# A change to a kernel

A Trainium2 kernel in raw Bass. Each change is traced through the code before it is run; then its result is given, and at the end why.

## The inputs

From the reference program:

~~~python
D_MODEL = 1024
BATCH = 1
SEQ = 1024
DEPTH = 2
DEC_BATCH = 8
DEC_SEQ = 8
PAST_LEN = 1024
PAGE_SIZE = 128
HEAD_DIM = 64
BLK = 128
DILATED = ((128, 1), (512, 4), (2048, 16))
N_DIL = len(DILATED)
H_A = D_MODEL // (2 * HEAD_DIM)
D_A = H_A * HEAD_DIM
QKV_A = N_DIL * 3 * D_A
D_B = D_MODEL // 2
GROUP_CH = 16
G_B = D_B // GROUP_CH
N_STATE = 64
H_C = D_MODEL // HEAD_DIM
KV_C = H_C // 4
WIN_C = 128
D_FF = 4 * D_MODEL
D_PLE = 256
N_AB = (DEPTH + 1) // 2
N_C = DEPTH // 2
RMS_EPS = 1e-6
NEG_INF = -1e30
kernel_name = 'hybrid_dilated_s5_sinkswa_decoder_step'
~~~

The reference program's inputs, by name, type and shape:

~~~text
x_prompt: float32 [1, 1024, 1024]
x_sample: float32 [8, 8, 1024]
cache_a1_kv: float32 [1, 8, 2, 128, 8, 64]
cache_a2_kv: float32 [1, 8, 2, 512, 8, 64]
cache_a3_kv: float32 [1, 8, 2, 1024, 8, 64]
state_b_re: float32 [1, 8, 32, 64]
state_b_im: float32 [1, 8, 32, 64]
cache_c_kv: float32 [1, 8, 2, 128, 4, 64]
p_prompt: float32 [2, 1, 1024, 256]
p_sample: float32 [2, 8, 8, 256]
w_in_ab: float32 [1, 1024, 5120]
w_out_ab: float32 [1, 1024, 1024]
ssm_a_re: float32 [1, 32, 64]
ssm_a_im: float32 [1, 32, 64]
ssm_log_dt: float32 [1, 32]
ssm_b_re: float32 [1, 32, 64, 16]
ssm_b_im: float32 [1, 32, 64, 16]
ssm_c_re: float32 [1, 32, 16, 64]
ssm_c_im: float32 [1, 32, 16, 64]
ssm_d: float32 [1, 512]
w_glu: float32 [1, 512, 512]
b_glu: float32 [1, 512]
w_in_c: float32 [1, 1024, 1536]
sinks_c: float32 [1, 16]
w_out_c: float32 [1, 1024, 1024]
g_pre_mix: float32 [2, 1024]
g_post_mix: float32 [2, 1024]
g_pre_ffn: float32 [2, 1024]
g_post_ffn: float32 [2, 1024]
g_ple: float32 [2, 1024]
w_ff1: float32 [2, 1024, 4096]
w_ff2: float32 [2, 4096, 1024]
w_ple: float32 [2, 256, 1024]
w_ple_gate: float32 [2, 1024, 1024]
~~~

## The kernel

This version passes the check below. Parts that the changes do not touch are left out, as marked.

~~~python
from contextlib import ExitStack, contextmanager
import concourse.bass as bass
from concourse import mybir
from concourse.alu_op_type import AluOpType as ALU
F32 = mybir.dt.float32
F32R = mybir.dt.float32r
ACT = mybir.ActivationFunctionType
AX = mybir.AxisListType.X
P = 128
D_MODEL = 1024
KC = D_MODEL // P
HEAD_DIM = 64
# ... lines 13 to 15 left out
NB, NS = 8, 8
SAMPLE = NB * NS
SEQ = 1024
# ... lines 19 to 23 left out
SEEN = (128, 512, 512)
# ... lines 25 to 33 left out
L_BLK, N_BLK = 8, SEQ // 8
# ... lines 35 to 52 left out
class Count:
    def __init__(self, sem):
        self.sem, self.base, self.extra = sem, 0, 0
# ... lines 56 to 58 left out
    def add(self, n=1):
        self.extra += n
        return self.at
@contextmanager
def turns(eng, n, per):
# ... lines 64 to 68 left out
    for c, k in per.items():
        assert c.extra == k, (c.sem, c.extra, k)
        c.base, c.extra = start[c] + n * k, 0
def build(nc, a):
    x_keep = nc.dram_tensor("x_keep", (P, KC, T), F32).ap()
    og = nc.dram_tensor("og", (3, SEQ, ROW), F32).ap()
    qk_keep = nc.dram_tensor("qk_keep", (P, 3, 8, SAMPLE), F32).ap()
    v_keep = nc.dram_tensor("v_keep", (SAMPLE, 3, 512), F32).ap()
    v_turn = nc.dram_tensor("v_turn", (SEQ, 512), F32).ap()
    u_turn = nc.dram_tensor("u_turn", (SAMPLE + SEQ, 512), F32).ap()
    s5_ca = nc.dram_tensor("s5_ca", (P, 2 * ST * 9 * 16), F32).ap()
# ... lines 80 to 85 stand in the diff
        def region(name, cols, *stages):
            made = []
            for stage in stages:
                with ExitStack() as s:
                    for n, c, dt in stage:
                        made.append(s.enter_context(nc.sbuf_tensor(n, [P, c], dt)))
# ... lines 92 to 96 left out
        def sem(name):
            return ctx.enter_context(nc.semaphore(name))
# ... lines 99 to 105 left out
        (_, tmp, rs, sq2, rst, side_lo, _, side_hi, q_st, sm, pr, pt, o_st, stat, vs_new, ks_new, sstat, og_in, c_w, ca_e, t_e, xt3, t_tab, h0, st_o, sx,
         ktc_sb, vc_in, cm_sb) = region(
# ... lines 108 to 112 left out
            [("vs_new", 3 * 512, F32), ("ks_new", 12 * SAMPLE, F32), ("sstat", 16, F32), ("og_in", 2 * 3 * ROW, F32), ("c_w", 128, F32)],
            [("ca_e", 2 * ST * 9 * 16, F32)],
            [("t_e", 2 * ST * N_BLK, F32), ("xt3", 1024, F32)],
            [("t_tab", 2 * ST * N_BLK, F32), ("h0", 2 * ST * NB, F32), ("st_o", 2 * ST + 2 * ST * NB, F32),
             ("sx", 4 * ST * NB, F32)],
            [("ktc_sb", 2048, F32), ("vc_in", 2048, F32), ("cm_sb", NB * SKC, F32)])
        (_, hid_hi0, hid_hi1, hid_lo0, hid_lo1, gate_hi, xd, v_sb, sc, ep, bc, bb, _, xt012, mix_in, ca, ub,
         kc_sb, vc_sb, qc_st, on_c) = region(
# ... lines 121 to 128 left out
            [("ca", 2 * ST * 9 * 16, F32), ("ub", L_BLK * 512, F32)],
            [("kc_sb", 2 * T, F32), ("vc_sb", 9 * 256, F32), ("qc_st", 2048, F32), ("on_c", 1024, F32)])
        hid_hi, hid_lo = (hid_hi0, hid_hi1), (hid_lo0, hid_lo1)
        (xa, z_hi, z_lo, sp_t, qb, qs, so, c_acc, bt, _, x12, _, bm_e, d_mat, _, b_mat,
         cs_s, cs_t, ocs, cstat) = region(
            "xa", KC * T,
            [("z_hi", 4 * T, F32R), ("z_lo", 4 * T, F32R)],
            [("sp_t", 12 * P, F32), ("qb", 768, F32), ("qs", 12 * SAMPLE, F32), ("so", 256, F32), ("c_acc", 1024, F32)],
            [("bt", 4096, F32), ("e3", 32, F32), ("x12", 2 * 2304, F32)],
            [("e4", 4128, F32), ("bm_e", 4096, F32)],
            [("d_mat", 4096, F32), ("e6", 512, F32), ("b_mat", 4096, F32)],
            [("cs_s", NB * SKC, F32), ("cs_t", 2048, F32), ("ocs", 512, F32), ("cstat", 64, F32)])
        (_, h_hi, h_lo, xd_late, ple, kt_sb0, kt_sb1, va, s_sb, sm_sb, hv, ut, rx, ys, ubs, _, zb_) = region(
# ... lines 142 to 146 left out
            [("hv", 2 * ST * S5_COLS, F32), ("ut", 32 * (N_BLK + NB), F32), ("rx", 4 * 1024, F32), ("ys", 512, F32),
             ("ubs", L_BLK * 512, F32)],
            [("e5", 12 * T, F32), ("zb", 4 * T, F32)])
        kt_sb = (kt_sb0, kt_sb1)
        psum = ctx.enter_context(nc.psum_tensor("psum", [P, 8, 512], F32))
        raw_in, hi_made, split, slot_done = sem("raw_in"), sem("hi_made"), sem("split"), sem("slot_done")
        full, free = sem("full"), (sem("free0"), sem("free1"))
        const_in = sem("const_in")
        x_half, x_in, x_out, x_made = sem("x_half"), sem("x_in"), sem("x_out"), sem("x_made")
        sq_made, sq_used, sums_read, inv_made = sem("sq_made"), sem("sq_used"), sem("sums_read"), sem("inv_made")
        tail_mm, tail_sq, tail_out, sig_made, kc_used, rst_mm = (
            sem(n) for n in ("tail_mm", "tail_sq", "tail_out", "sig_made", "kc_used", "rst_mm"))
        part_made, part_added, whole_sum = sem("part_made"), sem("part_added"), sem("whole_sum")
        scaled, hi_act, lo_made = sem("scaled"), sem("hi_act"), sem("lo_made")
        dve_own, act_own = sem("dve_own"), sem("act_own")
        q_ready, s_mm, s_masked, max_made, exp_made = (sem(n) for n in ("q_ready", "s_mm", "s_masked", "max_made", "exp_made"))
        pt_mm, pt_taken, pv_mm, o_made, o_out = (sem(n) for n in ("pt_mm", "pt_taken", "pv_mm", "o_made", "o_out"))
# ... lines 164 to 170 stand in the diff
        ssm_in, vec_act, u_out, ca_made, bt_made, bt_mm, b_evict, k_mm, k_evict, k_made, t_made, ca_parked, b_parked, k_parked, t_parked = (
            sem(n) for n in ("ssm_in", "vec_act", "u_out", "ca_made", "bt_made", "bt_mm", "b_evict", "k_mm", "k_evict",
                             "k_made", "t_made", "ca_parked", "b_parked", "k_parked", "t_parked"))
        kz_in, ub_in, bm_in, ubs_in, t_in, h0_in, d_in, ca_in, ys_out, ys_in = (
            sem(n) for n in ("kz_in", "ub_in", "bm_in", "ubs_in", "t_in", "h0_in", "d_in", "ca_in", "ys_out", "ys_in"))
        ut_mm, ut_act, ut_dve, v_mm, v_taken, ys_mm, ys_taken, hp_made, y_mm, y_taken, turn_mm, state_out = (
            sem(n) for n in ("ut_mm", "ut_act", "ut_dve", "v_mm", "v_taken", "ys_mm", "ys_taken", "hp_made", "y_mm",
                             "y_taken", "turn_mm", "state_out"))
        w_dif, w_exp, comb_made, so_made, mix_back, mix_high, mix_low = (
            sem(n) for n in ("w_dif", "w_exp", "comb_made", "so_made", "mix_back", "mix_high", "mix_low"))
        mix_out = (sem("mix_out0"), sem("mix_out1"))
        og_loaded = (sem("og_loaded0"), sem("og_loaded1"))
        def tiles(t, n):
            return t[:, :].rearrange("p (n c) -> p n c", n=n)
        XA, XD, TMP = tiles(xa, KC), tiles(xd, KC), tiles(tmp, 2)
# ... lines 186 to 195 left out
        TE, TT = (t[:, :].rearrange("p (c j b) -> p c j b", c=2, j=ST) for t in (t_e, t_tab))
        BM = b_mat[:, :].rearrange("p (c j k) -> p c j k", c=2, j=ST)
        DM = tiles(d_mat, 32)
        UB, UBS, YT = (t[:, :].rearrange("p (s f) -> p s f", s=L_BLK) for t in (ub, ubs, ub))
        UT, H0 = tiles(ut, 32), h0[:, :].rearrange("p (c j n) -> p c j n", c=2, j=ST)
        HV = hv[:, :].rearrange("p (c j n) -> p c j n", c=2, j=ST)
        V_CHUNKS = [(8 * z + j, n) for z in range(2) for j, n in ((0, 3), (3, 3), (6, 2))]
        V, VC, KCT = tiles(v_sb, 9), tiles(vc_sb, 9), tiles(kc_sb, 2)
# ... lines 204 to 208 left out
        def prompt_cols(g, i):
            if g == 0:
                return lambda x: x[:, :, bass.ds(SAMPLE + i * P, P)]
            if g == 1:
                return lambda x: x[:, :, bass.ds(SAMPLE + i[1] * 512 + i[0], P, 4)]
            return lambda x: x[:, :, bass.ds(SAMPLE + i, P, 8)]
# ... lines 215 to 222 left out
        def over_tiles(eng, g, per_tile, tile):
# ... lines 224 to 231 left out
            else:
# ... lines 233 to 236 left out
                first = 2 - g // 2
# ... lines 238 to 240 left out
        class Units:
            def __init__(self):
                self.full, self.done, self.free = Count(full), Count(slot_done), (Count(free[0]), Count(free[1]))
            def wait(self, eng, last):
                c = self.done if last else self.full
                eng.wait_ge(c.sem, c.add())
# ... lines 247 to 264 left out
        def _(sp):
            spl, stored, units = Count(split), Count(out_done), Units()
            made, oout, keeps = Count(o_made), Count(o_out), Count(kept)
            xin, xout, xm = Count(x_in), Count(x_out), Count(x_made)
            fed = [0]
            def feed(slot, first=False):
                if not first:
                    sp.wait_ge(split, spl.add())
                src = a["wall"][bass.ds(slot, 1), :, :].rearrange("a p n -> p (a n)")
                sp.dma_start(w_raw[:, :], src).then_inc(raw_in, 16)
            def feed_to(end):
                n = end - fed[0]
                if not fed[0]:
                    feed(0, first=True)
                    n, fed[0] = n - 1, 1
                if n > 0:
                    with turns(sp, n, {spl: 1}) as i:
                        feed(i + fed[0])
                fed[0] = end
            def store(dst, src):
                sp.dma_start(dst, src).then_inc(out_done, 16)
# ... lines 286 to 296 left out
            sp.dma_start(s5_k[:, :, 0:7 * 16], a["s5_zero"]).then_inc(kz_in, 16)
            feed_to(4)
            def load_keys(n, b):
                o = 0
                for g in range(3):
                    c = 4 * SEEN[g]
                    src = a["kt"][g].rearrange("n p (j r) -> n p j r", j=4)[bass.ds(n, 1), :, :, 0:SEEN[g]]
# ... lines 304 to 313 stand in the diff
                    for h in range(2):
                        src = a["v"][2].rearrange("n (i s) c -> s n i c", s=16)[2 * c + h, bass.ds(n, 1), :, :]
                        sp.dma_start(vb[64 * h:64 * h + 64, 512 * (5 + c):512 * (6 + c)],
                                     src.rearrange("n i c -> (n i) c")).then_inc(v_in[b], 16)
            def load_mask(z):
# ... lines 319 to 326 stand in the diff
                units.skip(4, 4)
                units.all_free(sp)
                w = min(ROWS[g], SEQ)
                if g:
                    sp.dma_start(v_turn.rearrange("(t p) c -> p t c", p=P), V[:, 0:8, :]).then_inc(v_out, 16)
                store(a["ovp"][g].rearrange("(t p) c -> p t c", p=P), V[:, 8 - w // P:8, :])
                store(a["ovs_new"][g], V[0:SAMPLE, 8, :])
                sp.dma_start(v_keep[:, g, :], V[0:SAMPLE, 8, :]).then_inc(kept, 16)
                feed_to(first + 5)
                if g:
                    sp.wait_ge(v_out, 16 * g)
                    sp.wait_ge(out_done, stored.at)
                    if g == 1:
                        for h in range(2):
                            sp.dma_start(V[:, h:8:2, :], v_turn.rearrange("(h n r) c -> h n r c", h=2, r=4)[h])\
                                .then_inc(v_turned, 16)
                    else:
                        sp.dma_start(V[:, 0:8, :], v_turn.rearrange("(n r) c -> n r c", r=8)).then_inc(v_turned, 16)
# ... lines 345 to 351 stand in the diff
                    sp.dma_start(s5_k[:, :, 7 * 16:15 * 16], bt[0:16, :].rearrange("p (g k) -> p g k", g=32)).then_inc(k_parked, 16)
# ... lines 353 to 358 stand in the diff
                store(a["okp"][g], XA[:, 4:8, PADS - w:PADS])
                store(a["oks_new"][g], XA[:, 4:8, 0:SAMPLE])
                sp.dma_start(qk_keep[:, g, :, :], XA[:, :, 0:SAMPLE]).then_inc(kept, 16)
                keeps.add(32)
                feed_to(first + 9)
                def tile(i, nk, before, after, g=g):
                    sp.wait_ge(o_made, made.add())
                    row = og[g]
                    if g == 0:
                        sp.dma_start(row[bass.ds(i * P, P), :], o_st[:, 0:ROW]).then_inc(o_out, 16)
                        oout.add(16)
                    elif g == 1:
                        dst = row.rearrange("(h n r) c -> h r n c", h=2, r=4)[i[1], bass.ds(i[0], 1), :, :]
                        sp.dma_start(dst.rearrange("r n c -> (r n) c"), o_st[:, 0:ROW]).then_inc(o_out, 16)
                        oout.add(16)
                    else:
                        dst = row.rearrange("(n r) c -> r n c", r=8)[bass.ds(i, 1), :, :]
                        sp.dma_start(dst.rearrange("r n c -> (r n) c"), o_st[:, 0:ROW]).then_inc(o_out, 16)
                        oout.add(16)
                if g < 2:
                    over_tiles(sp, g, {made: 1, oout: 16}, tile)
                else:
                    for t in range(8):
# ... lines 382 to 398 stand in the diff
                for b in range(2):
                    sp.wait_ge(ss_mm, smm.add())
                    load_keys(z * 2 + b, b)
                sp.wait_ge(ss_masked, masked.add())
                load_mask(z)
            def next_values(z):
                for b in range(2):
                    sp.wait_ge(kv_used, used.add())
                    load_values(z * 2 + b, b)
            def load_outputs(t):
                sp.dma_start(tiles(og_in, 2)[:, t % 2, :].rearrange("p (g c) -> p g c", g=3),
                             og[:, P * t:P * t + P, :].rearrange("g p c -> p g c")).then_inc(og_loaded[t % 2], 16)
            def mixed(t):
                sp.wait_ge(comb_made, t + 1)
# ... lines 413 to 418 stand in the diff
            for z in range(4):
                if z < 2:
# ... lines 421 to 448 stand in the diff
            sp.wait_ge(ys_out, 16)
            sp.dma_start(ys[0:SAMPLE, :], ys_turn.rearrange("n (s c) -> (n s) c", s=NS)).then_inc(ys_in, 16)
            sp.wait_ge(state_out, 1)
# ... lines 452 to 456 left out
            for layer in range(2):
# ... lines 458 to 466 left out
                feed_to(W_OUT[layer] + 7)
# ... lines 468 to 470 left out
                def copy_batch(n, layer=layer):
                    s = bass.ds(n, 1)
                    for g in ((2,) if layer == 0 else (0, 1)):
                        r = ROWS[g]
                        src = a["kt"][g].rearrange("n p (j r) -> n p j r", j=4)
                        store(a["oks"][g][s], src[s] if g == 2 else src[s, :, :, NS:r])
                        store(a["ovs"][g][s, 0:r - NS, :], a["v"][g][s, NS:r, :])
                    if layer == 1:
                        store(a["okc_s"][s, :, :, 0:ROWS_C - NS],
                              a["ktc"].rearrange("n p (j r) -> n p j r", j=2)[s, :, :, NS:ROWS_C])
                        store(a["ovc_s"][s, 0:ROWS_C - NS, :], a["vc"][s, NS:ROWS_C, :])
# ... lines 482 to 489 left out
                feed_to(W_PLE[layer])
# ... lines 491 to 495 left out
                if layer == 0:
# ... lines 497 to 511 left out
                    sp.dma_start(ktc_sb[:, :].rearrange("p (n c) -> p n c", n=NB), a["ktc"].rearrange("n p c -> p n c")).then_inc(sx_in, 16)
                    sp.dma_start(vc_in[:, :].rearrange("p (n c) -> p n c", n=NB), a["vc"].rearrange("n p c -> p n c")).then_inc(sx_in, 16)
                    sp.dma_start(cm_sb[:, :], a["cmask"]).then_inc(sx_in, 16)
# ... lines 515 to 522 left out
            sp.wait_ge(o_out, oout.at)
# ... lines 524 to 548 left out
        def _(pe):
# ... lines 550 to 580 left out
            def part_of_unit(slot, m, kc, c, XH, XL):
                WH, WL = halves(slot, KC)
# ... lines 583 to 622 left out
            def features(slot, XH, XL, kcs=KC, n_units=2, done=1, arriving=False, after={}, kcs_used=False):
                WH, WL = halves(slot, kcs)
                for m in range(n_units):
# ... lines 626 to 629 left out
                    for kc in range(kcs):
                        if arriving and m == 0:
                            pe.wait_ge(lo_made, lo.add())
                        for w, x in ((WH, XH), (WL, XH), (WH, XL)):
                            first, last = kc == 0 and w is WH and x is XH, kc == kcs - 1 and x is XL
# ... lines 635 to 647 left out
            def values(slot, XT=HH, XT_LO=HL, arriving=False):
                WH, WL = halves(slot, KC)
                for n, tt in enumerate(((0, 1, 2), (3, 4, 5), (6, 7), (8,))):
# ... lines 651 to 654 left out
                    def part_of(c, kc):
                        XH, XL = tokens[c](XT), tokens[c](XT_LO)
# ... lines 657 to 762 left out
            for g in range(3):
# ... lines 764 to 785 left out
                                                   CAE[rows, c, 4 * r + k, 0:8, :], start=c == 0, stop=c == 1)
                        mm.then_inc(k_mm, 1)
                slot_pairs(2, W_QKV + 6 * g + 2, HH, HL)
                u.all_free(pe)
# ... lines 790 to 796 stand in the diff
            qbm, kin, vin, ssm_, sse, stt_, spt_ = Count(qb_made), [Count(s) for s in k_in], [Count(s) for s in v_in], Count(ss_masked), Count(ss_norm), Count(st_taken), Count(spv_taken)
            som = Count(so_made)
            def pair_scores():
                for b in range(2):
# ... lines 801 to 807 left out
                for n in range(6):
                    g = n % 3
                    bank, first, width = (0, P + 64 * g, 64) if n < 3 else (g, 0, SEEN[g])
                    for b in range(2):
                        for j in range(4):
                            keys = KSN[:, 4 * g + j, :] if n < 3 else KK[g][b][:, j, :]
                            mm = pe.matmul(psum[32 * j:32 * j + 32, bank, first:first + width], QB[:, g, b, 32 * j:32 * j + 32], keys,
# ... lines 815 to 817 left out
            def pair_turned():
# ... lines 819 to 823 left out
                    pe.transpose(out, s_sb[:, o:o + P], ident[:, :])
                for g in range(3):
                    mm = pe.transpose(psum[0:64, 3, g * P:g * P + P], s_sb[:, P + 64 * g:P + 64 * g + 64], ident[:, :])
                mm.then_inc(st_mm, 1)
# ... lines 828 to 833 stand in the diff
                    for n in range(12):
                        rows = slice(0, 64 if n < 3 else P)
                        for j in range(4):
                            v = VSN[0:64, n, j * P:(j + 1) * P] if n < 3 else vb[:, n - 3, j * P:(j + 1) * P]
                            mm = pe.matmul(psum[32 * j:32 * j + 32, 6, b * P:b * P + P], PT[rows, n, 32 * j:32 * j + 32], v,
                                           start=n == 0, stop=n == 11)
                    mm.then_inc(kv_used, 1)
                pe.wait_ge(so_made, som.add())
                for b in range(2):
                    mm = pe.transpose(psum[:, 6, 256 + b * P:256 + b * P + P], so[:, b * P:b * P + P], ident[:, :])
                mm.then_inc(spv_mm, 1)
            pair_scores()
            for z in range(3):
                pair_turned()
                pair_scores()
# ... lines 849 to 863 stand in the diff
            pe.wait_ge(bm_in, 16)
# ... lines 865 to 870 stand in the diff
                    for c in range(2):
                        for h in range(2):
                            mm = pe.matmul(psum[64 * h:64 * h + 64, 2 * (i % 4) + c, j * (N_BLK + NB):(j + 1) * (N_BLK + NB)],
                                           BM[:, c, j0 + j, 64 * h:64 * h + 64], UT[:, 2 * (j0 + j) + h, :], start=True, stop=True)
                mm.then_inc(v_mm, 1)
            def block_outputs(r, bank, rows_out, cols, states):
                for k in range(4):
                    j = 4 * r + k
                    for h in range(2):
                        pe.matmul(psum[0:rows_out, bank + h, k * P:k * P + P], UT[:, 2 * j + h, cols], DM[:, 2 * j + h, :],
                                  start=True, stop=False)
                    for c in range(2):
                        for h in range(2):
                            rows = slice(64 * h, 64 * h + 64)
# ... lines 885 to 891 stand in the diff
                if r == 0:
                    pe.wait_ge(v_taken, 8)
                if r >= 2:
                    pe.wait_ge(ys_taken, 2 * (r - 1))
                block_outputs(r, 4 + 2 * (r % 2), NB, slice(N_BLK, N_BLK + NB), lambda c, j: H0[:, c, j, :]).then_inc(ys_mm, 1)
            for z in range(2):
# ... lines 898 to 909 left out
                for r in (2 * z, 2 * z + 1):
                    pe.wait_ge(y_taken, 2 * (r + 1))
                    for k in range(L_BLK):
# ... lines 913 to 930 left out
            for layer in range(2):
                if layer == 1:
# ... lines 933 to 940 left out
                    for t in range(9):
                        first = 0 if t == 8 else SAMPLE + t * P
                        mm = pe.transpose(psum[:, 6, 8 * t:8 * t + 8], rs[0:8, first:first + P], ident[0:8, 0:8])
                    mm.then_inc(rst_mm, 1)
                    slot_pairs(1, W_QC + 2, HL, HH)
                    slot_ready()
                    features(W_KC, HL, HH)
                    slot_ready()
# ... lines 949 to 955 stand in the diff
                    for n in range(NB):
                        o = (n % 2) * SKC
                        for out, keys in ((psum[:, n // 2, o:o + P], [KS[:, n, j] for j in range(2)]),
                                          (psum[:, n // 2, o + P:o + SKC], [KCT[:, j, 0:SAMPLE] for j in range(2)])):
# ... lines 960 to 1017 left out
        def _(act):
# ... lines 1019 to 1025 left out
            def log_of(dst, src):
                act.activation(dst, src, ACT.Ln, bias=param[:, C_EPS:C_EPS + 1]).then_inc(sums_read, 1)
                rd.add()
            def inverse_root(dst):
                act.wait_ge(sums_read, rd.at)
                act.activation(dst, dst, ACT.Exp, scale=-0.5).then_inc(inv_made, 1)
# ... lines 1032 to 1042 left out
            parts, wholes, squr = Count(part_added), Count(whole_sum), Count(sq_used)
            def high(dst, src, ready, n):
                act.wait_ge(ready, n)
                act.activation(dst, src, ACT.Copy).then_inc(hi_act, 1)
# ... lines 1047 to 1050 left out
            def take(dst, m, last, func=ACT.Copy, **kw):
                u.wait(act, last)
                act.activation(chunked(dst), UNIT[m % 2], func, **kw).then_inc(free[m % 2], 1)
# ... lines 1054 to 1058 left out
            def take_values(buf, cols):
                for n, (t, k) in enumerate(((0, 3), (3, 3), (6, 2), (8, 1))):
# ... lines 1061 to 1063 left out
                    act.activation(buf[rows, t:t + k, cols], psum[rows, 3 * s:3 * s + k, 0:256], ACT.Copy).then_inc(free[s], 1)
                    u.free[s].add()
            def attend(g, heads):
# ... lines 1067 to 1076 left out
                def tile(i, nk, before, after):
# ... lines 1078 to 1089 left out
                    def turned_out(k, nk):
# ... lines 1091 to 1093 left out
                        act.activation(pt[:, o:o + 512].rearrange("p (h c) -> p h c", h=2)[:, :, 0:nk * P],
                                       psum[:, 2 + k % 2, :].rearrange("p (h c) -> p h c", h=2)[:, :, 0:nk * P],
                                       ACT.Copy).then_inc(pt_taken, 1)
# ... lines 1097 to 1143 left out
            for k in range(2):
                take_values(V, slice(256 * k, 256 * k + 256))
            act.wait_ge(lo_made, lo.at)
            for g in range(3):
# ... lines 1148 to 1150 left out
                else:
                    act.wait_ge(u_out, 32)
                for k in range(2):
                    take_values(V, slice(256 * k, 256 * k + 256))
                if g == 0:
                    for r in range(8):
                        act.wait_ge(bt_mm, r + 1)
                        act.activation(bm_e[:, 512 * r:512 * r + 512], psum[:, 6 + r % 2, :], ACT.Copy).then_inc(b_evict, 1)
                    act.wait_ge(b_parked, 16)
                    act.wait_ge(k_parked, 16)
# ... lines 1161 to 1165 left out
            smx, stm, kvu = Count(ss_max), Count(st_mm), Count(kv_used)
# ... lines 1167 to 1170 left out
            def pair_probs_turned():
                act.wait_ge(st_mm, stm.add())
                act.wait_ge(kv_used, kvu.at)
                act.activation(PT[0:64, 0:3, :], psum[0:64, 3, 0:384].rearrange("p (g c) -> p g c", g=3), ACT.Copy)
                act.activation(PT[:, 3:11, :], psum[:, 4:6, :].rearrange("p b (n c) -> p (b n) c", c=P), ACT.Copy)
                act.activation(PT[:, 11, :], psum[:, 3, 384:512], ACT.Copy).then_inc(st_taken, 1)
            pair_exp()
            for z in range(4):
# ... lines 1179 to 1189 stand in the diff
            act.wait_ge(ut_mm, 9)
            act.activation(UT[:, :, N_BLK:], psum[:, 4, 0:32 * NB].rearrange("p (g b) -> p g b", g=32), ACT.Copy).then_inc(ut_act, 1)
            act.wait_ge(zeroed, 2)
            for i, (j0, n) in enumerate(V_CHUNKS):
                act.wait_ge(v_mm, i + 1)
                for c in range(2):
                    act.activation(HV[:, c, j0:j0 + n, 1:], psum[:, 2 * (i % 4) + c, 0:n * (N_BLK + NB)].rearrange("p (j b) -> p j b", j=n),
                                   ACT.Copy).then_inc(v_taken, 1)
            def groups(t, r, h):
                return t[:, :, r * P:(r + 1) * P].rearrange("p s (k h c) -> p h k s c", k=4, h=2)[:, h]
            for r in range(4):
                act.wait_ge(ys_mm, r + 1)
                for h in range(2):
                    act.activation(groups(UBS, r, h)[0:NB], psum[0:NB, 4 + 2 * (r % 2) + h, :].rearrange("p (k s c) -> p k s c", k=4, s=NS),
                                   ACT.Copy).then_inc(ys_taken, 1)
            for z in range(2):
                for r in (2 * z, 2 * z + 1):
                    act.wait_ge(y_mm, r + 1)
                    for h in range(2):
                        act.activation(groups(YT, r, h), psum[:, 2 * r + h, :].rearrange("p (k s c) -> p k s c", k=4, s=L_BLK),
                                       ACT.Copy).then_inc(y_taken, 1)
# ... lines 1211 to 1215 left out
                for r in (2 * z, 2 * z + 1):
                    act.wait_ge(turn_mm, r + 2)
                    act.activation(ZB[:, r, SAMPLE:PADS].rearrange("p (b s) -> p s b", s=L_BLK),
# ... lines 1219 to 1225 left out
            high(HH[:, 0:4, 0:SAMPLE], tiles(oas, 4), spv_taken, 4)
            lo.add()
            for m in range(4):
# ... lines 1229 to 1233 left out
                for b in range(2):
                    act.wait_ge(turned, n_turn.add())
                    act.activation(HH[:, 0:4, SAMPLE + (2 * m + b) * P:SAMPLE + (2 * m + b + 1) * P],
                                   psum[:, 6 + b, :].rearrange("p (k c) -> p k c", c=P), ACT.Copy).then_inc(mix_high, 1)
            high(HH[:, 7, :], TMP[:, 1, :], scaled, scl.add())
            lo.add(4)
            for layer in range(2):
                if layer == 1:
                    act.wait_ge(rst_mm, 1)
                    act.activation(rst[:, :], psum[:, 6, 0:72].rearrange("p (t k) -> p t k", k=8)[:, :, 0], ACT.Copy).then_inc(act_own, 1)
# ... lines 1244 to 1265 left out
                    act.activation(PTC[0:64, 8:16, :], psum[0:64, 6:8, :].rearrange("p b (n c) -> p (b n) c", c=P),
                                   ACT.Copy).then_inc(st_taken, 1)
# ... lines 1268 to 1277 left out
                def tail_taken(c):
                    kc, cols = cut(c * KC)
                    if c == 0:
                        act.wait_ge(part_added, parts.at)
# ... lines 1282 to 1296 left out
                def high_of(X, kind, i):
                    kc, cols = cut(i)
                    act.wait_ge(x_made, xm.add())
                    act.activation(X[:, kc, cols], XA[:, kc, cols], ACT.Copy, scale=G[:, layer, kind, kc:kc + 1]).then_inc(hi_act, 1)
# ... lines 1301 to 1369 left out
                for m in range(8):
# ... lines 1371 to 1374 left out
                    if layer == 0:
                        late(part_added, parts.add() - 1)
                        act.activation(sq7, XA[:, m, :], ACT.Square).then_inc(part_made, 1)
                        act.activation(HL[:, m, :], XA[:, m, :], ACT.Copy, scale=G[:, 1, 0, m:m + 1]).then_inc(hi_act, 1)
# ... lines 1379 to 1383 left out
        def _(dve):
# ... lines 1385 to 1397 left out
            def low(dst, src, high_):
                dve.wait_ge(hi_act, hi.add())
                dve.tensor_tensor(dst, src, high_.bitcast(F32), ALU.subtract).then_inc(lo_made, 1)
# ... lines 1401 to 1415 left out
            def normalise(layer, kind):
                inverse()
                first = lo.at
                for kc in range(KC + 1):
                    if kc < KC:
                        if kc >= 2:
                            dve.wait_ge(lo_made, first + kc - 1)
# ... lines 1423 to 1470 left out
            def attend(g, heads):
# ... lines 1472 to 1483 left out
                def outputs():
                    dve.wait_ge(pv_mm, n_pv.add(steps))
                    inv = stat[:, 64:64 + heads].unsqueeze(2).broadcast_to([P, heads, HEAD_DIM])
                    if heads == H_A:
                        dst, n = o_st[:, 0:512], n_out.add(16)
                    else:
                        late(turned, n_turn.at)
                        n_turn.add()
                        dst = on_c[:, :]
# ... lines 1493 to 1667 left out
            dve.wait_ge(ca_parked, 16)
# ... lines 1669 to 1677 left out
            dve.wait_ge(t_parked, 16)
            dve.memset(QST, 0.0).then_inc(zeroed, 1)
            u.skip(4, 4)
            for g in range(3):
                u.skip(2, 2, 2, 2, 4, 4)
# ... lines 1683 to 1691 stand in the diff
                for b in range(2):
                    for par in range(2):
                        rows = slice(64 * par, 64 * par + 64)
                        out = QB[rows][:, :, b, :, 16 * b + 8 * par:16 * b + 8 * par + 8]
                        ins = dve.tensor_scalar(out, QSF[rows, :, :, bass.ds(z * 16 + b * 8, 8)], HEAD_DIM ** -0.5, None, ALU.mult)
                    ins.then_inc(qb_made, 1)
                    ssm_.add()
            def pair_softmax():
                dve.wait_ge(ss_mm, ssm_.at)
                dve.wait_ge(mask_in, mi.add(16))
# ... lines 1702 to 1711 left out
            def pair_taken(z):
                dve.wait_ge(spv_mm, spv.add())
                for par in range(2):
                    rows = slice(64 * par, 64 * par + 64)
                    for b in range(2):
                        at = 16 * b + 8 * par
                        src = psum[rows, 6, 256 + b * P:256 + b * P + P].rearrange("p (j c) -> p j c", j=4)[:, :, at:at + 8]
                        ins = copy(OAS[rows, :, z * 16 + b * 8:z * 16 + b * 8 + 8], src)
                        if not (par and b):
                            step(ins)
                ins.then_inc(spv_taken, 1)
# ... lines 1723 to 1762 left out
            dve.wait_ge(t_in, 16)
# ... lines 1764 to 1786 left out
            dve.wait_ge(h0_in, 16)
# ... lines 1788 to 1817 left out
            for layer in range(2):
                if layer == 1:
# ... lines 1820 to 1840 left out
                    for j in range(2):
                        for o in range(2):
                            for par in range(2):
                                src = XA[64 * par:64 * par + 64, 4 * j + 2 * o:4 * j + 2 * o + 2, 0:SAMPLE]
# ... lines 1845 to 1863 left out
                    O = psum[:, 0:2, :].rearrange("p b (n c) -> p (b n) c", n=4)
                    for j in range(2):
                        for o in range(2):
                            for par in range(2):
                                src = O[64 * o:64 * o + 64, :, j * 64 + o * 32 + par * 8:j * 64 + o * 32 + 32]
# ... lines 1869 to 1874 left out
                    ins.then_inc(spv_taken, 1)
# ... lines 1876 to 1943 left out
def _layouts(i):
# ... lines 1945 to 2018 left out
    h0 = [states(f(k)[0].transpose(1, 2, 0)) for k in ("state_b_re", "state_b_im")]
# ... lines 2020 to 2084 left out
~~~

## The check

Each version is built for the chip and then run in the instruction-level simulator with its race detector on. The run must end, and the outputs must be finite and agree with the reference within bounds. A version can fail by a data race, a semaphore race, a deadlock, NaN or inf, wrong values, a read of memory that it has not written, or a refusal by the build. The simulator fills memory that was never written with NaN and refuses most reads of bytes that still belong to an earlier tile. The race detector takes semaphore waits and drains, with what follows from them, as order. Queue order serves between TensorE's matmuls and transposes, except in the row-tile case below; on another engine it does not order a compute instruction's write after an earlier compute instruction's read, whatever the distance. It also counts as data races, when nothing orders them, two engines on one PSUM bank and 32-partition quadrant, reads included; two matmuls from different row tiles of one tiling mode into one bank and quadrant; and two Pool instructions in which different Q7 cores both read or both write the same 16 partitions, the cores being counted from each operand's start partition. A wait on an engine's compute instruction covers its earlier compute instructions. Most reads of SBUF or PSUM bytes last written under another tensor's name are refused, padding included.

## Change 1, to the kernel above

~~~diff
--- before.py
+++ after.py
@@ -80,6 +80,7 @@
     s5_b = nc.dram_tensor("s5_b", (P, 2 * ST * P), F32).ap()
     s5_t = nc.dram_tensor("s5_t", (P, 2 * ST * N_BLK), F32).ap()
     s5_k = nc.dram_tensor("s5_k", (16, 32, 15 * 16), F32).ap()
+    s5_d = nc.dram_tensor("s5_d", (P, 32, P), F32).ap()
     mix = nc.dram_tensor("mix", (SEQ, 512), F32).ap()
     ys_turn = nc.dram_tensor("ys_turn", (NB, NS * 512), F32).ap()
     with ExitStack() as ctx:
@@ -164,7 +165,7 @@
         turned, zeroed = sem("turned"), sem("zeroed")
         ss_max, vec_arg = sem("ss_max"), sem("vec_arg")
         out_done, kept, v_out, v_turned = sem("out_done"), sem("kept"), sem("v_out"), sem("v_turned")
-        sx_in, kv_used, mask_in = sem("sx_in"), sem("kv_used"), sem("mask_in")
+        sx_in, vs_in, kv_used, mask_in, d_spread = sem("sx_in"), sem("vs_in"), sem("kv_used"), sem("mask_in"), sem("d_spread")
         k_in, v_in = (sem("k_in0"), sem("k_in1")), (sem("v_in0"), sem("v_in1"))
         qb_made, ss_mm, ss_masked, ss_exp, ss_norm = (sem(n) for n in ("qb_made", "ss_mm", "ss_masked", "ss_exp", "ss_norm"))
         st_mm, st_taken, spv_mm, spv_taken = (sem(n) for n in ("st_mm", "st_taken", "spv_mm", "spv_taken"))
@@ -304,10 +305,11 @@
                     sp.dma_start(kt_sb[b][:, o:o + c].rearrange("p (j r) -> p j r", j=4), src.rearrange("n p j r -> (n p) j r"))\
                         .then_inc(k_in[b], 16)
                     o += c
-            def load_values(n, b):
+            def load_values(n, b, parts=range(4)):
                 vb = (va, v_sb)[b]
-                sp.dma_start(vb[:, 0:512], a["v"][0][bass.ds(n, 1), :, :].rearrange("n p c -> p (n c)")).then_inc(v_in[b], 16)
-                for c in range(4):
+                if 0 in parts:
+                    sp.dma_start(vb[:, 0:512], a["v"][0][bass.ds(n, 1), :, :].rearrange("n p c -> p (n c)")).then_inc(v_in[b], 16)
+                for c in parts:
                     sp.dma_start(vb[:, 512 * (1 + c):512 * (2 + c)],
                                  a["v"][1][bass.ds(n, 1), P * c:P * c + P, :].rearrange("n p c -> p (n c)"))\
                         .then_inc(v_in[b], 16)
@@ -319,8 +321,11 @@
                 sp.dma_start(sm_sb[:, :], a["smask"][bass.ds(z, 1), :, :].rearrange("z p c -> p (z c)")).then_inc(mask_in, 16)
             units.skip(4, 4)
             units.all_free(sp)
-            sp.dma_start(u_turn[SAMPLE:SAMPLE + SEQ, :].rearrange("(t p) c -> p t c", p=P), V[:, 0:8, :]).then_inc(u_out, 16)
-            sp.dma_start(u_turn[0:SAMPLE, :], V[0:SAMPLE, 8, :]).then_inc(u_out, 16)
+            for s in range(L_BLK):
+                dst = u_turn[SAMPLE:SAMPLE + SEQ, :].rearrange("(t b s) c -> s b t c", t=8, s=L_BLK)[L_BLK - 1 - s]
+                sp.dma_start(dst, V[s:P:L_BLK, 0:8, :]).then_inc(u_out, 16)
+                dst = u_turn[0:SAMPLE, :].rearrange("(b s) c -> s b c", s=NS)[NS - 1 - s]
+                sp.dma_start(dst, V[s:SAMPLE:NS, 8, :]).then_inc(u_out, 16)
             for g in range(3):
                 first = W_QKV + 6 * g
                 feed_to(first + 4)
@@ -345,7 +350,6 @@
                 if g == 0:
                     sp.wait_ge(ca_made, 1)
                     sp.dma_start(s5_ca, ca_e[:, :]).then_inc(ca_parked, 16)
-                    feed_to(first + 6)
                     sp.wait_ge(b_evict, 8)
                     sp.dma_start(s5_b, bm_e[:, :]).then_inc(b_parked, 16)
                     sp.wait_ge(k_made, 1)
@@ -353,6 +357,16 @@
                     feed_to(first + 7)
                     sp.wait_ge(t_made, 1)
                     sp.dma_start(s5_t, t_e[:, :]).then_inc(t_parked, 16)
+                elif g == 1:
+                    sp.wait_ge(k_parked, 16)
+                    sp.wait_ge(kz_in, 16)
+                    for k in range(L_BLK):
+                        sp.dma_start(s5_d[16 * k:16 * k + 16, :, :], s5_k[:, :, 16 * k:16 * k + P]).then_inc(d_spread, 16)
+                        if k in (2, 5):
+                            feed_to(first + 6 + k // 3)
+                    sp.wait_ge(u_out, 32 * L_BLK)
+                    sp.wait_ge(t_parked, 16)
+                    sp.dma_start(ub[:, :], u_turn[SAMPLE:SAMPLE + SEQ, :].rearrange("(b s) c -> b (s c)", s=L_BLK)).then_inc(ub_in, 16)
                 units.skip(2, 2, 2, 2)
                 feed_to(first + 8)
                 units.all_free(sp)
@@ -382,17 +396,17 @@
                         tile(t, 1, None, None)
                         if t in (0, 2):
                             load_keys(t // 2, t // 2)
-                        elif t == 4:
+                        elif t == 3:
                             load_mask(0)
-                            load_values(0, 0)
+                        elif t >= 4 and t < 6:
+                            load_values(0, 0, (range(2), range(2, 4))[t - 4])
                 sp.wait_ge(out_done, stored.at)
             sp.wait_ge(kept, keeps.at)
-            sp.wait_ge(o_out, oout.at)
             sp.wait_ge(pv_mm, N_A_STEPS)
             sp.dma_start(tiles(qs, 3).rearrange("p g (j t) -> p g j t", j=4), qk_keep[:, :, 0:4, :]).then_inc(sx_in, 16)
             sp.dma_start(tiles(ks_new, 3).rearrange("p g (j t) -> p g j t", j=4),
                          qk_keep[:, :, 4:8, :]).then_inc(sx_in, 16)
-            sp.dma_start(vs_new[0:SAMPLE, :], v_keep.rearrange("t g c -> t (g c)")).then_inc(sx_in, 16)
+            sp.dma_start(vs_new[0:SAMPLE, :], v_keep.rearrange("t g c -> t (g c)")).then_inc(vs_in, 16)
             used, smm, masked = Count(kv_used), Count(ss_mm), Count(ss_masked)
             load_values(1, 1)
             def next_keys(z):
@@ -413,6 +427,7 @@
                 sp.dma_start(mix[P * t:P * t + P, :], c_acc[:, t % 2 * 512:t % 2 * 512 + 512]).then_inc(mix_out[t % 2], 16)
                 if t < 6:
                     load_outputs(t + 2)
+            sp.wait_ge(o_out, oout.at)
             load_outputs(0)
             load_outputs(1)
             next_keys(1)
@@ -421,28 +436,22 @@
                     next_keys(z + 2)
                 if z < 3:
                     next_values(z + 1)
+                else:
+                    sp.wait_ge(b_parked, 16)
+                    sp.dma_start(b_mat[:, :], s5_b).then_inc(bm_in, 16)
                 mixed(2 * z)
                 mixed(2 * z + 1)
-            sp.wait_ge(u_out, 32)
-            for parked in (ca_parked, b_parked, k_parked, t_parked):
-                sp.wait_ge(parked, 16)
-            sp.wait_ge(kz_in, 16)
-            for k in range(L_BLK):
-                src = u_turn[SAMPLE:SAMPLE + SEQ, :].rearrange("(b s) c -> s b c", s=L_BLK)[L_BLK - 1 - k]
-                sp.dma_start(UB[:, k, :], src).then_inc(ub_in, 16)
-            sp.dma_start(b_mat[:, :], s5_b).then_inc(bm_in, 16)
+            sp.wait_ge(ca_parked, 16)
             sp.wait_ge(kv_used, 8)
             sp.wait_ge(ss_norm, 4)
+            sp.dma_start(ubs[0:NB, :], u_turn[0:SAMPLE, :].rearrange("(b s) c -> b (s c)", s=NS)).then_inc(ubs_in, 16)
+            sp.dma_start(t_tab[:, :], s5_t).then_inc(t_in, 16)
+            sp.dma_start(h0[:, :], a["h0"]).then_inc(h0_in, 16)
             sp.wait_ge(spv_taken, 4)
             sp.wait_ge(mix_out[0], 64)
             sp.wait_ge(mix_out[1], 64)
-            for k in range(L_BLK):
-                src = u_turn[0:SAMPLE, :].rearrange("(n s) c -> s n c", s=NS)[NS - 1 - k]
-                sp.dma_start(UBS[0:NB, k, :], src).then_inc(ubs_in, 16)
-            sp.dma_start(t_tab[:, :], s5_t).then_inc(t_in, 16)
-            sp.dma_start(h0[:, :], a["h0"]).then_inc(h0_in, 16)
-            for k in range(L_BLK):
-                sp.dma_start(DM[16 * k:16 * k + 16, :, :], s5_k[:, :, 16 * k:16 * k + P]).then_inc(d_in, 16)
+            sp.wait_ge(d_spread, 16 * L_BLK)
+            sp.dma_start(d_mat[:, :], s5_d.rearrange("p g k -> p (g k)")).then_inc(d_in, 16)
             sp.dma_start(ca[:, :], s5_ca).then_inc(ca_in, 16)
             sp.wait_ge(ys_taken, 8)
             sp.dma_start(ys_turn, ubs[0:NB, :]).then_inc(ys_out, 16)
@@ -790,7 +799,7 @@
                 if g:
                     pe.wait_ge(v_turned, (0, 32, 48)[g])
                 attend(g, H_A, XA[:, 4:8, :], V)
-            pe.wait_ge(sx_in, 48)
+            pe.wait_ge(sx_in, 32)
             pe.wait_ge(o_made, n_o.at)
             KSN, VSN = tiles(ks_new, 12), tiles(vs_new, 3)
             QB, PT = qb[:, :].rearrange("p (g b c) -> p g b c", g=3, b=2), tiles(sp_t, 12)
@@ -828,6 +837,7 @@
                 pe.wait_ge(st_taken, stt_.at)
             def pair_outputs():
                 pe.wait_ge(spv_taken, spt_.add() - 1)
+                pe.wait_ge(vs_in, 16)
                 for b in range(2):
                     pe.wait_ge(v_in[b], vin[b].add(208))
                     vb = tiles((va, v_sb)[b], 9)
@@ -849,15 +859,14 @@
                 pair_outputs()
             pair_turned()
             pair_outputs()
-            pe.wait_ge(spv_taken, 4)
-            pe.wait_ge(ub_in, 16 * L_BLK)
+            pe.wait_ge(ub_in, 16)
             for r in range(8):
                 if r >= 4:
                     pe.wait_ge((ut_act, ut_dve)[r % 2], (r - 4) // 2 + 1)
                 for q in range(4):
                     mm = pe.transpose(psum[:, r % 4, q * P:(q + 1) * P], ub[:, bass.ds(4 * r + q, P, 32)], ident[:, :])
                 mm.then_inc(ut_mm, 1)
-            pe.wait_ge(ubs_in, 16 * L_BLK)
+            pe.wait_ge(ubs_in, 16)
             for g in range(32):
                 mm = pe.transpose(psum[:, 4, g * NB:(g + 1) * NB], ubs[0:NB, bass.ds(g, P, 32)], ident[0:NB, 0:NB])
             mm.then_inc(ut_mm, 1)
@@ -865,6 +874,8 @@
             pe.wait_ge(ut_act, 5)
             pe.wait_ge(ut_dve, 4)
             for i, (j0, n) in enumerate(V_CHUNKS):
+                if i == 3:
+                    pe.wait_ge(spv_taken, 4)
                 if i >= 4:
                     pe.wait_ge(v_taken, 2 * (i - 3))
                 for j in range(n):
@@ -885,7 +896,7 @@
                             mm = pe.matmul(psum[0:rows_out, bank + h, k * P:k * P + P], states(c, j)[rows], CA[rows, c, j, 1:9, :],
                                            start=False, stop=c == 1)
                 return mm
-            pe.wait_ge(d_in, 16 * L_BLK)
+            pe.wait_ge(d_in, 16)
             pe.wait_ge(ca_in, 16)
             pe.wait_ge(h0_in, 16)
             for r in range(4):
@@ -949,7 +960,7 @@
                     values(W_VC, HL, HH)
                     u.all_free(pe)
                     attend(0, H_C, KCT, VC)
-                    pe.wait_ge(sx_in, 48 + 48)
+                    pe.wait_ge(sx_in, 32 + 48)
                     pe.wait_ge(qb_made, 9)
                     QS = qc_st[:, :].rearrange("p (n j c) -> p n j c", n=NB, j=2)
                     KS, VS = ktc_sb[:, :].rearrange("p (n j r) -> p n j r", n=NB, j=2), tiles(vc_in, NB)
@@ -1179,11 +1190,16 @@
                 pair_probs_turned()
                 if z < 3:
                     pair_exp()
-                act.wait_ge(kv_used, kvu.add(2))
-                act.activation(so[:, :], psum[:, 6, 0:256], ACT.Copy).then_inc(so_made, 1)
+                def outputs_out():
+                    act.wait_ge(kv_used, kvu.add(2))
+                    act.activation(so[:, :], psum[:, 6, 0:256], ACT.Copy).then_inc(so_made, 1)
+                if z < 3:
+                    outputs_out()
                 for b in range(2):
                     act.wait_ge(w_dif, n_sc.add())
                     act.activation(c_w[:, b * 64 + 32:b * 64 + 56], c_w[:, b * 64 + 8:b * 64 + 32], ACT.Exp).then_inc(w_exp, 1)
+                if z == 3:
+                    outputs_out()
             for r in range(0, 8, 2):
                 act.wait_ge(ut_mm, r + 1)
                 act.activation(UT[:, 4 * r:4 * r + 4, 0:N_BLK], psum[:, r % 4, :].rearrange("p (g b) -> p g b", g=4), ACT.Copy).then_inc(ut_act, 1)
@@ -1683,9 +1699,9 @@
                 attend(g, H_A)
             smk, mi, ssm_, sse, spv, stt_ = (Count(ss_masked), Count(mask_in), Count(ss_mm), Count(ss_exp), Count(spv_mm), Count(st_mm))
             QSF, QB = qs[:, :].rearrange("p (g j t) -> p g j t", g=3, j=4), qb[:, :].rearrange("p (g b j c) -> p g b j c", g=3, b=2, j=4)
-            dve.wait_ge(sx_in, 48)
             dve.wait_ge(pv_mm, N_A_STEPS)
             step(dve.memset(qb[:, :], 0.0))
+            dve.wait_ge(sx_in, 32)
             OAS = tiles(oas, 4)
             def pair_queries(z):
                 late(ss_mm, ssm_.at)
~~~

### Trace

1. Hunks, in order.
- New DRAM `s5_d` (128, 32, 128).
- New semaphores `vs_in`, `d_spread`.
- `load_values` gains `parts`.
- `u_turn` is written by 16 DMAs on `u_out` instead of 2, in reversed step order, from `V[s:P:L_BLK, ...]`.
- At g=0 one `feed_to(first + 6)` goes. At g=1 `s5_d` is filled by 8 DMAs, and `ub` is loaded after `u_out` 256 and `t_parked`.
- The `load_mask(0)` and `load_values(0, 0)` trips change; the `o_out` wait moves down; `vs_new` counts on `vs_in`.
- `b_mat` loads at z=3; `ubs`, `t_tab`, `h0` load before `spv_taken`; `d_mat` loads by one DMA.
- PE: `sx_in` 32 and 80, `vs_in` 16, `ub_in` 16, `ubs_in` 16, `d_in` 16; `spv_taken` 4 moves to chunk i=3.
- ACT: at z=3 the `so` copy follows the two `w_exp`. DVE: the `sx_in` wait drops to 32 and follows the memset.

2. `u_turn` shapes. `"(t b s) c -> s b t c"` with t=8, s=8 gives b=16, so the destination is [16, 8, 512]; the source `V[s:128:8, 0:8, :]` is [16, 8, 512]. s=0 writes index 7, s=7 writes index 0. A row of `"(b s) c -> b (s c)"` then holds, at slot k, token 7-k, which matches the old `UB[:, k, :]` load from `[L_BLK - 1 - k]`. Sample part: `V[s:64:8, 8, :]` is [8, 512], into [8, 512]. The partition step of 8 sits in dim 0, where the Trainium skill's DMA rules want partition movement. Values agree.

3. Who waits on `u_out`? Each trip of s adds 32, the last total is 256. SP waits `32 * L_BLK` = 256 before reading `u_turn`, so the new read is covered. The other waiter is ACT, in `for g in range(3)`: `else: act.wait_ge(u_out, 32)`, followed by `take_values(V, slice(256 * k, ...))`. No hunk of the diff touches this line, so it still says 32. Formerly 32 was both DMAs complete; now it is two of sixteen.

4. Does the shortfall bite? The wait sits in front of ACT's writes `buf[rows, t:t + k, cols]` into `V` for g=0. The DMAs for s=1 to 7 read partitions s, s+8, ... of the same V, all token tiles. At `u_out` = 32 only two DMAs' worth of increments have arrived, and up to fourteen may still be reading V.

5. Does something else order the sixteen reads before ACT's write? After the loop SP runs `feed_to(first + 4)`, whose weight DMA is issued later on the same queue. The Trainium skill's DMA page says completion is not FIFO per issuing engine, and the weights behind ACT's writes to V for g=0 are fed by `feed_to(4)` before the loop, so a full unit reaching ACT does not cover the sixteen reads. `units.all_free(sp)` before the loop orders ACT's earlier writes ahead of the reads, not the reads ahead of later writes. SP's 256 wait comes only at g=1. Lines 1148 to 1150 are left out, but they are the head of the branch whose `else` is quoted; for g=0 the printed wait is the guard.

6. Which kind of fault is that? All sixteen DMAs are issued with no wait between them, each adding 16 to one semaphore. A threshold of 32 can be met by s=0's pair, by any other pair, or, as the skill page warns for DMAs sharing a semaphore, by partial engine completions of several. So the wait itself is ambiguous: different increments can meet it. What it was to protect, V, is then overwritten under running reads, a write against an unordered read. The kernel elsewhere keeps such counts apart: `og_loaded` and `mix_out` have one semaphore per slot, and this change splits `vs_in` from `sx_in` so that 32 is a full count. Both faults share one cause; the wait comes before the write.

7. `sx_in`: two DMAs make 32, PE and DVE wait 32, the later three make 80 and PE waits `32 + 48`. `vs_in` 16 is waited in `pair_outputs` before `VSN` is read. These are full counts.

8. `load_values(0, 0)` over two trips: parts {0,1} bring the `v[0]` DMA plus two trips of c, parts {2,3} two more. Per c there are three DMAs, so 1 + 12 = 13, times 16 is 208, as PE waits. Closed.

9. `s5_d`: k=7 reads `s5_k[:, :, 112:240]`, inside 240, after `k_parked` and `kz_in`. Destinations are eight disjoint 16-row bands. `d_mat` is loaded after `d_spread` 128. Closed by that wait.

10. `ub` early: ca is 2·ST·144·4 bytes, and ub follows it in its stage. The old code already loaded ub ahead of SP's own wait for `kv_used` 8. The new load has `t_parked` as its fence against the other names there; the uses of `sc`, `ep`, `bc`, `bb` are in omitted lines, so nothing is concluded.

11. `b_mat` starts at 16384 + 2048 = 18432 bytes; the stage of `sp_t` to `c_acc` ends at 6144 + 3072 + 3072 + 1024 + 4096 = 17408. No overlap with the pair work. `t_tab` over `og_in` follows `mixed(7)`, whose `comb_made` 8 covers the combine reads; `vs_new` is covered by `kv_used` 8.

12. PE's early transposes use banks 0 to 4. Bank 6, read by DVE in `pair_taken`, is first written at chunk i=3 (banks 6, 7), which now waits `spv_taken` 4. Banks 3 to 5 were emptied before `st_taken`, which PE waits for. That move holds.

13. ACT at z=3: `so_made` now follows two `w_dif` waits. If DVE's `pair_taken(3)` came before those combines, a cycle would close; the order is in omitted DVE lines, so it stays open and carries no verdict.

14. Weighing. The stale `act.wait_ge(u_out, 32)` is certain from printed lines and lies early, before the g=0 attention, ahead of steps 10 and 13. It should show first as a wait that sixteen unordered DMA increments can meet in different ways, and next as ACT's write to V racing with the DMA reads. Since the wait is passed before the write, a semaphore race is the forecast, with a data race on V as the near alternative.

Verdict before the run: it fails with a semaphore race (chance of passing: 4 in 100).

### Result

The version failed with a semaphore race.

~~~text
SemaphoreRace: Activation (I-13949) waits for semaphore $168 u_out >= 32, which can be met by SP (I-79) (incremented it to 16), SP (I-80) (incremented it to 32) and also by SP (I-83) (incremented it to 80), SP (I-84) (incremented it to 96): on hardware the wait may pass after either.
~~~

## Trying a fix

Step 3 found this. Activation's wait is `act.wait_ge(u_out, 32)`; SP's I-79 and I-80 bring `u_out` to 16 and 32, while I-83 and I-84, unordered with them, can supply the same counts. Only the complete total, `32 * L_BLK` = 256, leaves no uncounted increment.

~~~diff
--- before.py
+++ after.py
@@ -1161,5 +1161,5 @@
                     act.wait_ge(kept, 32 * g)
                 else:
-                    act.wait_ge(u_out, 32)
+                    act.wait_ge(u_out, 32 * L_BLK)
                 for k in range(2):
                     take_values(V, slice(256 * k, 256 * k + 256))
~~~

Sixteen increments of 16 make 256, so the wait needs all of them and every read of V ends before ACT rewrites it. The sixteen DMAs need nothing from ACT after that wait, so no cycle arises there. The remaining risk is a fault hidden so far: the early load of `ub`, the later `o_out` wait, or the z=3 order on ACT, all of which rest on left-out lines. Chance of passing: 77 in 100.

The patched version passed the check.

The pass confirms that 256 is the right threshold for Activation's wait, in the simulator; the patched version was not run on a chip. It cures the fault, since all sixteen reads of V must now end first, and gives up no part of the change. SP's printed wait already had the full count, so no other printed place needs mending. The three risks in the forecast raised no error; the try marked them as resting on left-out lines.

## Why change 1 failed

With equal DMA increments, as here, a wait for at least a count is safe only when each increment that it does not count is ordered after the wait or after the counted ones; the message names I-83 and I-84, for which neither holds. Before the change two DMAs used `u_out`, so 32 was the full count and held back `take_values(V, ...)`. On a chip (not run), DMAs sharing a semaphore can, by the Trainium skill's DMA page, fill one another's count, so ACT could overwrite V under a running read.

The trace in hindsight. The forecast of a semaphore race was right. Steps 3 and 6 decided it and hold. Step 4's "up to fourteen" counts whole DMAs; with the partial increments of step 6, all sixteen may still be reading on a chip.

The second fault named, ACT's write to V under running reads, is closed in the patched version by the same wait. Steps 10 and 13 rested on left-out lines; the patched version keeps both the early `ub` load and the ACT order at z=3, and the check found no fault in either. That settles the simulator only.

To carry over. When one DMA is split into several on the same semaphore, find every wait on it, on all engines. Check that each threshold still counts every transfer which that wait has to cover, and that each increment it leaves out is ordered after the wait or after the counted ones. The sixteen DMAs here are issued with no wait between them and all read V, so only the full count serves; SP's wait had it and ACT's did not.
